# A change to a kernel

A Trainium2 kernel in Tile. Each change is traced through the code before it is run; then its result is given, and at the end why.

## The inputs

From the reference program:

~~~python
D_MODEL = 1024
BATCH = 1
SEQ = 1024
DEPTH = 1
N_MEM = 256
EPS = 1e-6
HEAD_DIM = 64
DIL_PATTERNS = ((128, 1), (512, 4), (2048, 16))
N_GROUPS = len(DIL_PATTERNS)
ATTN_SLOTS = 4
ATTN_HEADS = N_GROUPS * ATTN_SLOTS
ATTN_WIDTH = ATTN_HEADS * HEAD_DIM
ATTN_OUT = ATTN_SLOTS * HEAD_DIM
ROT_DIM = HEAD_DIM // 4
ROPE_THETA = 500000.0
CONV_WIDTH = 768
CONV_K = 3
MEM_HEADS = 4
MEM_HEAD_DIM = 128
MEM_WIDTH = MEM_HEADS * MEM_HEAD_DIM
N_BRANCH = 3
IN_SIZES = (ATTN_WIDTH, ATTN_WIDTH, ATTN_WIDTH, CONV_WIDTH, CONV_WIDTH, CONV_WIDTH,
            MEM_WIDTH, N_BRANCH * D_MODEL)
IN_COLS = sum(IN_SIZES)
IN_SPLITS = tuple(int(c) for c in np.cumsum(IN_SIZES)[:-1])
N_EXPERT_GROUPS = 4
EXPERTS_PER_GROUP = 8
N_EXPERTS = N_EXPERT_GROUPS * EXPERTS_PER_GROUP
TOP_K = 2
EXPERT_FF = 512
MOE_BLOCK = 256
kernel_name = 'hybrid_dilated_conv_mem_hmoe_block'
~~~

The reference program's inputs, by name, type and shape:

~~~text
x: float32 [1, 1024, 1024]
mem: float32 [1, 256, 1024]
positions: int32 [1, 1024]
g_mix: float32 [1, 1024]
g_mem: float32 [1, 1024]
w_in: float32 [1, 1024, 8192]
g_qn_attn: float32 [1, 64]
g_kn_attn: float32 [1, 64]
w_conv: float32 [1, 3, 768]
w_mem_kv: float32 [1, 1024, 1024]
g_qn_mem: float32 [1, 128]
g_kn_mem: float32 [1, 128]
w_proj_attn: float32 [1, 256, 1024]
w_proj_conv: float32 [1, 768, 1024]
w_proj_mem: float32 [1, 512, 1024]
w_out: float32 [1, 1024, 1024]
g_ffn: float32 [1, 1024]
w_router_group: float32 [1, 1024, 4]
b_router_group: float32 [1, 4]
w_router_expert: float32 [1, 1024, 32]
b_router_expert: float32 [1, 32]
w_gate: float32 [1, 32, 1024, 512]
w_up: float32 [1, 32, 1024, 512]
w_down: float32 [1, 32, 512, 1024]
~~~

## The kernel

This version passes the check below. Parts that the changes do not touch are left out, as marked.

~~~python
import math
from fractions import Fraction
from contextlib import ExitStack
import numpy as np
import concourse.bass as bass
import concourse.tile as tile
from concourse import mybir
from concourse.masks import make_identity
from concourse._compat import with_exitstack
F32 = mybir.dt.float32
F32R = mybir.dt.float32r
BF = mybir.dt.bfloat16
I32 = mybir.dt.int32
U32 = mybir.dt.uint32
AF = mybir.ActivationFunctionType
OP = mybir.AluOpType
# ... lines 17 to 19 left out
P = 128
S = 1024
D = 1024
NT = S // P
KT = D // P
# ... lines 25 to 32 left out
NE = 32
# ... lines 34 to 39 left out
class WStream:
    def __init__(self, nc, raw, hl, raw_bufs, hl_bufs):
# ... lines 42 to 44 left out
        self.n_raw = self.n_split = self.n_done = 0
    def add(self, shape, loads):
        self.specs.append((shape, loads))
        return len(self.specs) - 1
    def _load(self):
        i = self.n_raw
# ... lines 51 to 59 left out
        self.n_raw += 1
    def _split(self):
        i = self.n_split
        while self.n_raw <= i:
            self._load()
        r = self.raws.pop(i)
        n = r.shape[1]
        t = self.hl.tile([P, 2, 512], F32R, name="whl", tag="whl")
        self.nc.scalar.activation(t[:, 0, :n], r, AF.Copy)
        self.nc.vector.tensor_tensor(t[:, 1, :n], r, t[:, 0, :n].bitcast(F32), OP.subtract)
        self.parts[i] = t
        self.n_split += 1
        while self.n_raw < min(len(self.specs), self.n_split + self.raw_bufs):
            self._load()
    def start(self):
        while self.n_raw < min(len(self.specs), self.raw_bufs):
            self._load()
    def get(self, i):
        while self.n_split <= i:
            assert self.n_split < self.n_done + self.hl_bufs
            self._split()
        return self.parts[i]
    def done(self, i, k=1):
        assert i == self.n_done
        self.n_done += 1
        self.parts.pop(i)
        self.pump(k)
    def pump(self, k=1):
        while k > 0 and self.n_split < min(len(self.specs), self.n_done + self.hl_bufs):
            self._split()
            k -= 1
# ... lines 91 to 98 stand in the diff
        while True:
            for k, (t, _, fn) in enumerate(self.q):
                if all_ or t <= self.t:
                    self.q.pop(k)
                    fn()
# ... lines 104 to 118 stand in the diff
                      w_conv, w_mem_kv, g_qn_mem, g_kn_mem, w_proj_attn, w_proj_conv,
                      w_proj_mem, w_out, g_ffn, w_rg, b_rg, w_re, b_re, w_gate, w_up, w_down,
                      out):
    nc = tc.nc
    ctx.enter_context(tc.manual_schedule())
# ... lines 124 to 131 left out
    bigA = ctx.enter_context(tc.tile_pool(name="bigA", bufs=4))
    bigB = ctx.enter_context(tc.tile_pool(name="bigB", bufs=4))
    r8 = ctx.enter_context(tc.tile_pool(name="r8", bufs=6))
    m8 = ctx.enter_context(tc.tile_pool(name="m8", bufs=2))
    mm = ctx.enter_context(tc.tile_pool(name="mm", bufs=4, space=PSUM))
    tr = ctx.enter_context(tc.tile_pool(name="tr", bufs=2, space=PSUM))
    sm = ctx.enter_context(tc.tile_pool(name="sm", bufs=2, space=PSUM))
# ... lines 139 to 145 stand in the diff
        return bigA.tile([P, 2, 1024], dt, name=name, tag="a8")
    def b8(name, dt=F32):
        return bigB.tile([P, 2, 1024], dt, name=name, tag="b8")
    def bank(name="mmb"):
        return mm.tile([P, 512], F32, name=name, tag="mm")
# ... lines 151 to 154 left out
    def st(shape, name, dt=F32, bufs=None):
        return small.tile(shape, dt, name=name, tag=name, **({"bufs": bufs} if bufs else {}))
    def bc_rows(ap, n):
        return bass.AP(tensor=ap.tensor, offset=ap.offset, ap=[[0, P], [1, n]])
    def rsqrt(ss, n, inv_d):
        a = st([P, n], f"rq_a{n}")
        nc.vector.tensor_scalar(a, ss, inv_d, EPS, op0=OP.mult, op1=OP.add)
        y = st([P, n], f"rq_y{n}")
        nc.vector.tensor_scalar(y.bitcast(I32), a.bitcast(I32), -0.5, float(0x5F3759DF),
                                op0=OP.mult, op1=OP.add)
        t = st([P, n], f"rq_t{n}")
# ... lines 166 to 170 left out
    def rsqrt_pool(ss, n, inv_d):
        a, y, t = (st([P, n], f"rp_{c}{n}", bufs=1) for c in "ayt")
        nc.gpsimd.tensor_scalar(a, ss, inv_d, EPS, op0=OP.mult, op1=OP.add)
        nc.gpsimd.tensor_scalar(y.bitcast(I32), a.bitcast(I32), -0.5, float(0x5F3759DF),
# ... lines 175 to 183 left out
        nc.tensor.matmul(ps, lhsT=lh, rhs=rh, start=first, stop=False)
        nc.tensor.matmul(ps, lhsT=lh, rhs=rl, start=False, stop=False)
        nc.tensor.matmul(ps, lhsT=ll, rhs=rh, start=False, stop=last)
    def split(hi, lo, src, g=None):
        if g is None:
            nc.scalar.activation(hi, src, AF.Copy)
            nc.vector.tensor_tensor(lo, src, hi.bitcast(F32), OP.subtract)
        else:
            nc.scalar.activation(hi, src, AF.Copy, scale=g)
            nc.vector.scalar_tensor_tensor(lo, src, g, hi.bitcast(F32), op0=OP.mult, op1=OP.subtract)
# ... lines 194 to 252 left out
    hT = [r8.tile([P, 2, S], F32R, name=f"hT{k}", tag="r8") for k in range(6)]
# ... lines 254 to 275 left out
    at = ExitStack()
    atc = at.enter_context(tc.tile_pool(name="atc", bufs=1))
# ... lines 278 to 302 left out
    def rope_tables():
# ... lines 304 to 309 left out
        for j in range(8):
            nc.gpsimd.tensor_scalar(ang[:, :, j], pf, float(inv[j]), None, op0=OP.mult)
        two_pi = Fraction(62831853071795864769252867665590057683943387987502, 10 ** 49)
        MAGIC = 1.5 * 2.0 ** 23
        def parts(unit, bits, n):
            c, rem = [], unit
            for _ in range(n):
                q = Fraction(2) ** (math.floor(math.log2(float(rem))) - bits + 1)
                v = int(rem / q) * q
                c.append(float(v))
# ... lines 320 to 326 left out
        def turns(n, a, unit):
            nc.gpsimd.tensor_scalar(n, a, float(1 / unit), MAGIC, op0=OP.mult, op1=OP.add)
# ... lines 329 to 348 left out
        def sines():
            nc.vector.tensor_scalar(tt, ang, -1.0, None, op0=OP.mult)
            nc.vector.tensor_tensor(tt, ang, tt, OP.max)
            hp = float(np.float32(math.pi / 2))
            nc.vector.tensor_scalar(tt, tt, -1.0, hp, op0=OP.mult, op1=OP.add)
            nc.vector.tensor_scalar(tt, tt, float(math.pi / 2 - hp), None, op0=OP.add)
# ... lines 355 to 358 left out
    jp = atc.tile([P, 256], F32, name="jp")
    maskI = atc.tile([P, 256], F32, name="maskI")
    maskE = atc.tile([P, 128], F32, name="maskE")
    mask3 = atc.tile([P, 128], F32, name="mask3")
# ... lines 363 to 369 stand in the diff
    nc.gpsimd.dma_start(gqk[:, 1], bc_rows(g_kn_attn, HD))
    def att_consts():
        nc.gpsimd.iota(jp, pattern=[[1, 256]], base=0, channel_multiplier=-1,
                       allow_small_or_imprecise_dtypes=True)
# ... lines 374 to 377 left out
        nc.gpsimd.iota(par, pattern=[[1, 128]], base=128, channel_multiplier=-1)
        nc.vector.tensor_scalar(par, par, 1, None, op0=OP.bitwise_and)
        nc.vector.tensor_scalar(mask3, par, 0.0, None, op0=OP.is_equal)
        for m_ in (maskI, maskE, mask3):
            nc.vector.tensor_scalar(m_, m_, -1.0, -NEG, op0=OP.add, op1=OP.mult)
# ... lines 383 to 393 stand in the diff
        sq = smb("sq")
        nc.scalar.activation(sq, ps, AF.Square)
        ss = st([P, 8], "ss8")
        nc.vector.tensor_reduce(ss, sq.rearrange("p (h d) -> p h d", d=HD), AX.X, OP.add)
        y = rsqrt(ss, 8, 1.0 / HD)
        qn = atp.tile([P, 8, HD], F32, name="qn", tag="qn", bufs=3)
        nc.vector.tensor_tensor(qn, ps.rearrange("p (h d) -> p h d", d=HD),
                                y[:, :, None].to_broadcast([P, 8, HD]), OP.mult)
        qv = qn.rearrange("p (s h) d -> p s h d", s=2)
        nc.gpsimd.tensor_tensor(qv, qv, gqk[:, :, None, :].to_broadcast([P, 2, 4, HD]), OP.mult)
# ... lines 404 to 406 left out
        for o_, c in ((rA, 0), (rB, 1)):
            for s in range(2):
                nc.gpsimd.tensor_tensor(o_[:, :, s], rot[:, :, s],
                                        cs[:, c, t][:, None, :].to_broadcast([P, 8, 8]), OP.mult)
        nc.gpsimd.tensor_tensor(rot[:, :, 0], rA[:, :, 0], rB[:, :, 1], OP.subtract)
        nc.gpsimd.tensor_tensor(rot[:, :, 1], rA[:, :, 1], rB[:, :, 0], OP.add)
        def tp():
            if t == 0:
                qT[g], kT[g] = a8("qT"), a8("kT")
# ... lines 416 to 420 left out
            L = S // dil
            for c, dst in ((0, qT[g]), (1, kT[g])):
                for pr in range(2):
# ... lines 424 to 426 left out
                    if c == 0:
                        nc.scalar.activation(d, src, AF.Copy)
# ... lines 429 to 431 left out
        E.later(4 if t == 0 else lag.get(t, 3), tp)
    def qk_units(g):
        def unit(t):
            def u():
# ... lines 436 to 440 left out
                ps = bank()
                for kt in range(KT):
                    w = ws.get(W["qk", g][kt])
                    mm3(ps, hcols(kt, slice(t * P, (t + 1) * P)), (w[:, 0], w[:, 1]),
# ... lines 445 to 550 left out
    def softmax_unit(ps, nh, nk, mask, qt, h0, g):
        pt = atp.tile([P, 512], F32, name="pt", tag="pt", bufs=4)
        sg = statg[g]
        for h in range(nh):
            c = slice(h * nk, (h + 1) * nk)
            nc.vector.tensor_tensor_reduce(out=pt[:, c], in0=ps[h], in1=mask, scale=1.0,
                                           scalar=-3e38, op0=OP.add, op1=OP.max,
                                           accum_out=sg[:, qt, 0, h0 + h:h0 + h + 1])
        nb = st([P, 4], "nb")
        nc.vector.tensor_scalar(nb[:, :nh], sg[:, qt, 0, h0:h0 + nh], -0.125, None, op0=OP.mult)
        for h in range(nh):
            c = slice(h * nk, (h + 1) * nk)
            nc.scalar.activation(pt[:, c], pt[:, c], AF.Exp, bias=nb[:, h:h + 1], scale=0.125,
                                 accum_out=sg[:, qt, 1, h0 + h:h0 + h + 1])
        return pt
    def pT_of(pt):
# ... lines 567 to 570 left out
        nc.scalar.activation(r, p, AF.Copy)
        return r
    def att_units(g):
        dil = DILS[g]
        L = S // dil
# ... lines 576 to 578 left out
        og[g] = b8(f"og{g}")
        ov = og[g].rearrange("p a (i r) -> p a r i", r=dil)
        sel = lambda T_, h: T_[(h % 2) * 64:(h % 2 + 1) * 64, h // 2]
        def four():
            b_ = [bank(), bank()]
            return [b_[h % 2][:, (h // 2) * P:(h // 2 + 1) * P] for h in range(4)]
        def interior(r, i0, kt0, qt, pr):
            t0_ = r * L + i0
            def u():
                ps = [bank()[:, :256] for _ in range(2)]
# ... lines 589 to 594 left out
                def pv():
                    r_ = pT_of(pt)
                    def fin():
                        po = smb("po")
                        for h in range(2):
                            for kb in range(2):
                                c = (2 * h + kb) * P
                                nc.tensor.matmul(
                                    po[h * 64:(h + 1) * 64, :P],
                                    lhsT=v[:, kt0 + kb, (2 * pr + h) * 64:(2 * pr + h + 1) * 64],
# ... lines 605 to 611 stand in the diff
            base = r * L
            def u():
                ps = four()
                for h in range(4):
                    for s, (i0, kt_) in enumerate(((L - 64, kt_hi), (0, kt_lo))):
                        nc.tensor.matmul(ps[h][s * 64:(s + 1) * 64],
                                         lhsT=sel(q, h)[:, base + i0:base + i0 + 64],
# ... lines 619 to 621 left out
                def pv():
                    r_ = pT_of(pt)
                    def fin():
# ... lines 625 to 630 left out
                                    lhsT=v[:, kt_, h * 64:(h + 1) * 64],
                                    rhs=r_[:, h * P + s * 64:h * P + s * 64 + 64],
                                    start=True, stop=True)
                        pv_ = po[:, :256].rearrange("p (a c) -> p a c", a=2)
# ... lines 635 to 641 stand in the diff
            def u():
                ps = four()
                for h in range(4):
                    nc.tensor.matmul(ps[h],
# ... lines 646 to 648 left out
                def pv():
                    r_ = pT_of(pt)
                    def fin():
                        po = smb("po")
                        for h in range(4):
                            nc.tensor.matmul(
                                po[(h % 2) * 64:(h % 2 + 1) * 64, (h // 2) * P:(h // 2 + 1) * P],
                                lhsT=v[:, T, h * 64:(h + 1) * 64], rhs=r_[:, h * P:(h + 1) * P],
                                start=True, stop=True)
# ... lines 658 to 664 stand in the diff
            for s in range(7):
                for pr in range(2):
                    interior(0, 64 + 128 * s, s, s, pr)
            edge(0, 7, 0, 7)
# ... lines 669 to 692 left out
    def att_group(g, before, fillers, at):
        statg[g] = st([P, NT, 2, 4], "statg", bufs=2)
        for u in qk_units(g):
            E.unit(u)
        for u in before:
            E.unit(u)
        units = att_units(g)
        for i, u in enumerate(units):
            while at and at[0] == i:
                E.unit(fillers.pop(0))
                at.pop(0)
            E.unit(u)
        for u in fillers:
            E.unit(u)
        E.later(4, lambda: put_stats(g))
# ... lines 708 to 723 left out
        nc.scalar.activation(ee, ee, AF.Exp, scale=0.125)
# ... lines 725 to 730 left out
    def combine(ftp, ee, sel, oT1):
        fT = ftp.tile([12, S], F32, name="fT")
        for hf in range(2):
# ... lines 734 to 737 left out
            nc.scalar.activation(fT[:, hf * 512:(hf + 1) * 512], p[:12], AF.Copy)
        for pr in range(2):
            oT[pr] = b8("oT0", F32R) if pr == 0 else oT1
            for hf in range(2):
                def u(pr=pr, hf=hf):
                    o = slice(hf * 512, (hf + 1) * 512)
                    for g in range(3):
                        ps = bank()
# ... lines 746 to 751 left out
                    split(oT[pr][:, 0, o], oT[pr][:, 1, o], og[0][:, pr, o])
                E.later(1 + 2 * pr + hf, u)
    merged = []
    def gate_steps(chunks, jj, o, last, cuts=()):
        pg = bank()
# ... lines 757 to 767 left out
    def proj_mm(chunks, nk, zT, jj, o, last):
        pp = bank()
# ... lines 770 to 777 left out
    halves = [(jj, hf, slice(hf * 512, (hf + 1) * 512), jj == 1 and hf == 1)
              for jj in range(2) for hf in range(2)]
    def gate0(cb, jj, hf, o, last, raw=False, cuts=()):
# ... lines 781 to 784 left out
        def end():
            pg = next(g)
            if len(merged) <= cb:
                E.flush()
                merged.append(a8("merged"))
# ... lines 790 to 796 stand in the diff
        return [step] * len(cuts) + [end]
    def proj0(cb, jj, hf, o, last):
        def u():
            pp = proj_mm([W["proj0"][cb]], 2, oT, jj, o, last)
            m_ = merged[cb][:, jj, o]
            nc.vector.tensor_tensor(m_, pp, m_, OP.mult)
            ws.pump()
        E.unit(u)
    def project(b, nk, zT, tp_, mid=None, gates={}):
        for cb in range(4):
            gch, pch = W["proj", b][cb]
            for jj, hf, o, last in halves:
                def u(jj=jj, hf=hf, o=o, last=last, cb=cb, gch=gch, pch=pch):
                    pg = gates.pop((cb, jj, hf), None) or gate_mm(gch, jj, o, last)
                    sg = tp_.tile([P, 512], F32, name="sg", tag="sg")
                    nc.scalar.activation(sg, pg, AF.Sigmoid)
# ... lines 813 to 815 left out
                    m_ = merged[cb][:, jj, o]
                    nc.vector.tensor_tensor(sg, pp, sg, OP.mult)
                    nc.gpsimd.tensor_tensor(m_, m_, sg, OP.add)
                    ws.pump()
                E.unit(u)
# ... lines 821 to 832 left out
    att_group(1, v2[:4], v2[4:] + [mem_kv(k_, m_) for k_ in ("mk", "mv") for m_ in range(2)],
# ... lines 834 to 837 left out
    for u in sum(g0[4:6], []):
        E.unit(u)
    at.close()
    with tc.tile_pool(name="oT1p", bufs=1) as o1p:
        oT1 = o1p.tile([P, 2, S], F32R, name="oT1")
        with tc.tile_pool(name="ftp", bufs=1) as ftp:
            ee, sel = group_weights(ftp)
            for u in sum(g0[6:10], []):
                E.unit(u)
# ... lines 847 to 853 stand in the diff
        zT = [b8(f"zT{j}", F32R) for j in range(4)]
        zT += [zp.tile([P, 2, S], F32R, name=f"zT{j}", tag=f"zT{j}") for j in range(4, 6)]
        with tc.tile_pool(name="cvp", bufs=1) as cv:
            up = cv.tile([P, S + 2], F32, name="up")
            nc.vector.memset(up[:, 0:1], 0.0)
            nc.vector.memset(up[:, S + 1:S + 2], 0.0)
            for j in range(6):
                cxs = {}
                def cpart(s, hf, j=j):
                    ps = bank()
                    o = slice(hf * 512, (hf + 1) * 512)
# ... lines 865 to 871 left out
                    if s == 0:
                        cxs[hf] = cv.tile([P, 512], F32, name="cx", tag="cx", bufs=2)
                        nc.scalar.activation(cxs[hf], ps, AF.Copy)
# ... lines 875 to 877 left out
                    else:
                        y = cv.tile([P, 512], F32, name="yc", tag="cx", bufs=2)
                        nc.scalar.activation(y, up[:, hf * 512:hf * 512 + 512], AF.Copy,
                                             scale=wc[:, j, 0:1])
# ... lines 882 to 886 left out
                        split(zT[j][:, 0, o], zT[j][:, 1, o], y)
                    ws.pump(2)
                for s in (0, 2, 1):
                    for hf in range(2):
                        E.unit(lambda s=s, hf=hf: cpart(s, hf))
        with tc.tile_pool(name="pjc", bufs=2) as pj:
# ... lines 893 to 897 left out
    kvs = mp.tile([P, 2 * D], F32, name="kvs")
    nc.gpsimd.dma_start(kvs, kv_d)
    kmT = kvs[:, 0:D].rearrange("p (h m) -> p h m", h=4)
    vm = kvs[:, D:2 * D].rearrange("p (k c) -> p k c", k=2)
# ... lines 902 to 908 left out
        ps = bank()
# ... lines 910 to 926 left out
    def mem_s(t, qm):
# ... lines 928 to 938 left out
        def softmax():
            dns = []
            for hp in range(2):
                pt = mpt.tile([P, 512], F32, name="mpP", tag="mpP", bufs=4)
                dn = st([P, 2], "mdn")
                for h in range(2):
                    c = slice(h * 256, (h + 1) * 256)
                    nc.scalar.activation(pt[:, c], sps[hp][:, c], AF.Exp, bias=nbs[hp][:, h:h + 1],
                                         scale=msc, accum_out=dn[:, h:h + 1])
# ... lines 948 to 982 left out
    for t in range(NT + 3):
        def u(t=t):
# ... lines 985 to 988 left out
            if carry:
                mem_pv(*carry.pop())
# ... lines 991 to 993 left out
            soft = mem_s(a, qm) if qm is not None else None
# ... lines 995 to 1000 left out
            if b >= 0:
                mem_pv(b, 0, r_)
                carry.append((b, 1, mem_pT(b, 1)))
# ... lines 1004 to 1008 left out
        E.unit(u)
    mem_pv(*carry.pop())
    mps.close()
    def msplit(t):
        m_ = m8.tile([P, 2, KT, P], F32R, name="mt", tag="m8")
        for cb in range(4):
            c = slice(2 * cb, 2 * cb + 2)
            split(m_[:, 0, c], m_[:, 1, c], merged[cb][:, :, t * P:(t + 1) * P])
        return m_
# ... lines 1018 to 1020 left out
    post = ctx.enter_context(tc.tile_pool(name="post", bufs=1, side="right"))
    iob = post.tile([P, P], BF, name="iob")
    iot = post.tile([P, NE], F32, name="iot")
    tri = post.tile([P, P], BF, name="tri")
    ones = post.tile([P, P], BF, name="ones")
    pcol = post.tile([P, 1], F32, name="pcol")
    aux = post.tile([P, NT, 9], BF, name="aux")
    base = post.tile([P, 9], BF, name="base")
    prio = post.tile([P, 4], F32, name="prio")
    xe = [post.tile([P, D], F32, name=f"xe{i}") for i in range(2)]
    wts = post.tile([P, 2, NT], F32, name="wts")
    pos = post.tile([P, NT, NE], F32, name="pos")
# ... lines 1033 to 1039 stand in the diff
    br = post.tile([P, 36], F32, name="br")
    wr = op_.tile([P, KT, 36], F32, name="wr")
    gfT = op_.tile([P, KT], F32, name="gfT")
    gffn = op_.tile([P, D], F32, name="gffn")
    def router_loads():
# ... lines 1045 to 1049 left out
        nc.gpsimd.dma_start(gffn, bc_rows(g_ffn, D))
    def router_consts():
        nc.gpsimd.tensor_tensor(wr, wr, gfT[:, :, None].to_broadcast([P, KT, 36]), OP.mult)
        nc.gpsimd.memset(ones, 1.0)
        nc.gpsimd.memset(base, 0.0)
        nc.gpsimd.memset(base[:, 1:2], 0.5)
        for t_ in xe:
            nc.gpsimd.memset(t_, 0.0)
        nc.gpsimd.iota(jq[:, 0], pattern=[[1, P]], base=0, channel_multiplier=-1,
                       allow_small_or_imprecise_dtypes=True)
        nc.gpsimd.iota(jq[:, 1], pattern=[[1, P]], base=1, channel_multiplier=0,
                       allow_small_or_imprecise_dtypes=True)
        nc.gpsimd.tensor_copy(iob, jq[:, 1])
        nc.gpsimd.tensor_scalar(iot, jq[:, 1, :NE], -1.0, None, op0=OP.add)
        nc.gpsimd.tensor_scalar(tri, jq[:, 0], 0.0, None, op0=OP.is_ge)
        nc.gpsimd.tensor_scalar(pcol, jq[:, 0, 0:1], -1.0, None, op0=OP.mult)
        nc.gpsimd.tensor_copy(aux[:, :, 0], pcol.to_broadcast([P, NT]))
        nc.gpsimd.tensor_scalar(aux[:, :, 1], iot[:, :NT], -64.0, None, op0=OP.add)
        nc.gpsimd.tensor_scalar(prio, iot[:, 0:4], -1.0, 4.0, op0=OP.mult, op1=OP.add)
    E.later(4, router_loads)
    E.later(6, router_consts)
    project(2, 4, omT, pj, first_split, mgates)
    pjs.close()
    gu_v = [w.rearrange("e (p a) f -> e p (a f)", a=8) for w in (w_gate, w_up)]
    dn_v = w_down.rearrange("e (p a) d -> e p (a d)", a=4)
    class XStream:
# ... lines 1076 to 1082 stand in the diff
            if kind == "dn":
                return i
            self.chunks += [(i, 0), (i, 1)]
# ... lines 1086 to 1092 stand in the diff
            self.n_raw += 1
        def ahead(self):
            while self.n_raw < min(len(self.specs), self.n_rel + self.n_ahead):
                self.load()
        def piece(self, i):
            while self.n_raw <= i:
                self.load()
            return self.raws[i]
        def release(self, i):
            self.raws.pop(i)
            self.n_rel += 1
            self.ahead()
        def split(self, eng=None):
            r, h = self.chunks[self.n_split]
            src = self.piece(r)[:, h]
            t = c8.tile([P, 2, 1024], F32R, name="xhl", tag="xhl")
            nc.scalar.activation(t[:, 0], src, AF.Copy)
            (eng or nc.vector).tensor_tensor(t[:, 1], src, t[:, 0].bitcast(F32), OP.subtract)
            self.parts[self.n_split] = t
            self.n_split += 1
            if h == 1:
                self.release(r)
        def get(self, i):
            while self.n_split <= i:
                self.split()
            return self.parts[i]
        def done(self, i):
            assert i == self.n_done
            self.n_done += 1
            self.parts.pop(i)
            for _ in range(2):
# ... lines 1124 to 1130 stand in the diff
                              for i in range(2)], [])
    def plan_dn(e):
        XW["d", e] = [xs_.add("dn", dn_v[e][:, i * 2048:(i + 1) * 2048]) for i in range(2)]
    for e in range(NE):
        plan_gu(0, e)
# ... lines 1136 to 1141 left out
    plan_dn(NE - 1)
    class Routing:
        def __init__(self, pool):
            T = lambda name, sh, dt=F32: pool.tile(sh, dt, name=name)
# ... lines 1146 to 1149 left out
            self.M = T("Mh", [P, 2, NT, NE], BF)
            self.gmx = T("gmx", [P, NT])
            self.oh = T("oh", [P, NT, 4])
            self.em = None
        def top2(self, a, b):
            n = b - a
            b4, b48 = [P, n, 4], [P, n, 4, 8]
            l_, oh, em, gmx = lg[:, a:b], self.oh[:, a:b], self.em[:, a:b], self.gmx[:, a:b]
            bl = [P, n, 36]
            nc.vector.tensor_tensor(l_, l_, rsx[:, a:b, None].to_broadcast(bl), OP.mult)
            nc.vector.tensor_tensor(l_, l_, br[:, None, :].to_broadcast(bl), OP.add)
            nc.vector.tensor_reduce(gmx, l_[:, :, 0:4], AX.X, OP.max)
            nc.vector.tensor_tensor(oh, l_[:, :, 0:4], gmx[:, :, None].to_broadcast(b4), OP.is_ge)
            nc.vector.tensor_tensor(oh, oh, prio[:, None, :].to_broadcast(b4), OP.mult)
            gp = st([P, n], f"gp{n}", bufs=1)
            nc.vector.tensor_reduce(gp, oh, AX.X, OP.max)
            nc.vector.tensor_tensor(oh, oh, gp[:, :, None].to_broadcast(b4), OP.is_equal)
            nc.vector.tensor_scalar(oh, oh, -2.0 * NEG, NEG, op0=OP.mult, op1=OP.add)
            nc.vector.tensor_tensor(em, l_[:, :, 4:36].rearrange("p t (g e) -> p t g e", g=4),
                                    oh[:, :, :, None].to_broadcast(b48), OP.min)
# ... lines 1170 to 1176 left out
            for c in range(2):
                nc.vector.tensor_tensor(self.M[:, c, a:b], iot[:, None, :NE].to_broadcast([P, n, NE]),
                                        self.idf[:, a:b, c][:, :, None].to_broadcast([P, n, NE]),
                                        OP.is_equal)
            nc.vector.tensor_tensor(self.M[:, 0, a:b], self.M[:, 0, a:b], self.M[:, 1, a:b], OP.add)
        def ranks(self):
            M = self.M
            ps = smb("rank")
            rk = ps[:, :256].rearrange("p (t e) -> p t e", e=NE)
            nc.tensor.matmul(ps[:, :256], lhsT=tri, rhs=M[:, 0].rearrange("p t e -> p (t e)"),
                             start=True, stop=False)
            for i in range(NT - 1):
                nc.tensor.matmul(rk[:, i + 1:], lhsT=ones,
                                 rhs=M[:, 0, i][:, None, :].to_broadcast([P, NT - 1 - i, NE]),
                                 start=False, stop=(i == NT - 2))
            nc.vector.tensor_copy(aux[:, :, 2], self.idf[:, :, 0])
            nc.vector.tensor_tensor(pos, rk, M[:, 0], OP.mult)
        def rest(self):
            T = lambda name, sh: st(sh, name, bufs=1)
            pc = smb("count")
            for i in range(NT):
                nc.tensor.matmul(pc[:, :NE], lhsT=ones, rhs=self.M[:, 0, i], start=(i == 0),
                                 stop=(i == NT - 1))
            gd = T("gd", [P, NT, 4])
            nc.vector.tensor_tensor(gd, lg[:, :, 0:4], self.gmx[:, :, None].to_broadcast([P, NT, 4]),
                                    OP.subtract)
            nc.scalar.activation(self.ge, gd, AF.Exp)
            nc.vector.memset(nx, 0.0)
            for m_ in range(1, S // CAP):
                nc.vector.scalar_tensor_tensor(nx, pc[:, :NE], float(CAP * m_), nx, op0=OP.is_gt,
                                               op1=OP.add)
            tot = T("tot", [P, 1])
            nc.vector.tensor_reduce(tot, nx, AX.X, OP.add)
            nc.vector.tensor_copy(toti, tot)
            pg = T("pg", [P, NT])
            nc.vector.tensor_reduce(pg, self.ge, AX.X, OP.add)
            nc.vector.reciprocal(pg, pg)
            e2 = T("e2", [P, NT])
            nc.vector.tensor_tensor(e2, self.m8[:, :, 1], self.m8[:, :, 0], OP.subtract)
            nc.scalar.activation(e2, e2, AF.Exp)
            rs = T("rs", [P, NT])
            nc.vector.tensor_scalar(rs, e2, 1.0, None, op0=OP.add)
            nc.vector.reciprocal(rs, rs)
            nc.vector.tensor_tensor(wts[:, 0], pg, rs, OP.mult)
            nc.vector.tensor_tensor(wts[:, 1], wts[:, 0], e2, OP.mult)
            r = T("wrem", [P, 2, NT])
            nc.vector.tensor_copy(r, wts)
            for k in range(3):
                part = aux[:, :, 3 + 2 * k:5 + 2 * k].rearrange("p t c -> p c t")
                nc.vector.tensor_copy(part, r)
# ... lines 1227 to 1234 stand in the diff
            R = pool.tile([P, P], BF, name="R", tag="R", bufs=8)
            engs[i % len(engs)].tensor_scalar(R, iob, pos[:, i, e:e + 1], None, op0=OP.is_equal)
            RT[e].append(R)
    def pick_weight(w, c, flag):
        s2 = st([P, 2], "pw2", bufs=1)
        nc.vector.tensor_tensor(s2, c[:, 5:7], c[:, 7:9], OP.add)
        nc.vector.tensor_tensor(s2, s2, c[:, 3:5], OP.add)
        nf = st([P, 1], "pwn", bufs=1)
# ... lines 1243 to 1272 stand in the diff
            in_offset=bass.IndirectOffsetOnAxis(ap=idx[:, e:e + 1], axis=0),
            bounds_check=S - 1, oob_is_err=False)
    lg = post.tile([P, NT, 36], F32, name="lg")
    ssx = post.tile([P, NT, 2], F32, name="ssx")
    rsx = post.tile([P, NT], F32, name="rsx")
    x1 = [b8("x1") for _ in range(4)]
    for i in range(4):
        nc.sync.dma_start(x1[i], x[2 * i * P:2 * (i + 1) * P].rearrange("(a p) d -> p a d", p=P))
    def scale_rows(t, y):
        h2 = H2.pop(t)
        nc.scalar.activation(h2, h2, AF.Copy, scale=y)
        nc.scalar.dma_start(hbuf[t * P:(t + 1) * P], h2)
    H2 = {}
    def tail(t, hf):
        xr = x1[t // 2][:, t % 2]
        o = slice(hf * 512, (hf + 1) * 512)
        last = late.get("tile")
# ... lines 1290 to 1295 stand in the diff
                H2[t] = last[:, 0]
            else:
                H2[t] = op_.tile([P, D], F32, name="h2", tag="h2", bufs=2)
            nc.gpsimd.tensor_tensor(H2[t], xr, gffn, OP.mult)
        def norm(t0_):
            n = t + 1 - t0_
            ss = st([P, n], f"ss{n}")
            nc.vector.tensor_tensor(ss, ssx[:, t0_:t + 1, 0], ssx[:, t0_:t + 1, 1], OP.add)
            y = rsqrt(ss, n, 1.0 / D)
            nc.vector.tensor_copy(rsx[:, t0_:t + 1], y)
            def scale():
                for i in range(n):
                    scale_rows(t0_ + i, y[:, i:i + 1])
            return scale
        def tp():
# ... lines 1311 to 1315 left out
            for a in range(4):
                nc.tensor.transpose(p[:, a * P:(a + 1) * P],
                                    xr[:, hf * 512 + a * P:hf * 512 + (a + 1) * P], ident)
            nc.scalar.activation(xT, p, AF.Copy)
# ... lines 1320 to 1330 left out
    route = Routing(post)
    late = {}
    for hf in range(2):
        for t in range(NT):
            def u(t=t, hf=hf):
                nxt = (hf, t + 1) if t + 1 < NT else (hf + 1, 0)
                if nxt[0] < 2:
                    mts[nxt] = msplit(nxt[1])
                m_ = mts.pop((hf, t))
                ps = bank()
                for kt in range(KT):
                    w = ws.get(W["out", hf][kt])
                    mm3(ps, (m_[:, 0, kt], m_[:, 1, kt]), (w[:, 0], w[:, 1]),
# ... lines 1344 to 1346 left out
                    if kt == 2 and "tp" in late:
                        late["lgt"] = late.pop("tp")()
                    if kt == 5 and "lgt" in late:
                        late.pop("lgt")()
                        if "scale" in late:
                            late.pop("scale")()
                            if (hf, t) == (1, NT - 1):
                                while xs_.n_raw < 10:
                                    xs_.load(nc.scalar)
                xr = x1[t // 2][:, t % 2, hf * 512:(hf + 1) * 512]
                nc.vector.tensor_tensor(xr, ps, xr, OP.add)
# ... lines 1358 to 1360 left out
                if hf == 1 and t == 6:
                    late["scale"] = norm(6)
                    route.em = late["tile"][:, 1, 512:768].rearrange("p (t g e) -> p t g e", t=NT, g=4)
                    route.top2(0, 4)
                elif hf == 1 and t == 7:
                    late["norm"] = norm
                elif hf == 1 and t % 2:
                    late["scale"] = norm(t - 1)
                ws.pump()
                if (hf, t) == (0, 1):
                    for _ in range(6):
                        xs_.load()
            E.unit(u)
    E.flush()
# ... lines 1375 to 1377 left out
    c8 = c8s.enter_context(tc.tile_pool(name="c8", bufs=XHL))
    moe = c8s.enter_context(tc.tile_pool(name="moe", bufs=1))
    lgt = late["tp"]()
    for _ in range(2):
        xs_.split(nc.gpsimd)
    late["norm"](7)()
    lgt()
# ... lines 1385 to 1394 stand in the diff
    XT, G, ACT_, AT = {}, {}, {}, {}
    def xeT(e):
        v = xe[e % 2].rearrange("p (c a) -> p a c", a=KT)
        t = m8.tile([P, 2, KT, P], F32R, name="xT", tag="m8")
        for q in range(2):
            p = trb()
            for a in range(4):
                nc.tensor.transpose(p[:, a * P:(a + 1) * P], v[:, 4 * q + a], ident)
            pv = p.rearrange("p (a c) -> p a c", a=4)
            split(t[:, 0, 4 * q:4 * q + 4], t[:, 1, 4 * q:4 * q + 4], pv)
        XT[e] = t
    def proj_e(k, e, mid=None):
        ps = bank()
        t = XT[e]
        for a in range(KT):
            if a == 4 and mid:
                mid()
            ch = XW["gu"[k], e][a // 2]
            w = xs_.get(ch)
            c = slice((a % 2) * 512, (a % 2 + 1) * 512)
            mm3(ps, (t[:, 0, a], t[:, 1, a]), (w[:, 0, c], w[:, 1, c]), a == 0, a == KT - 1)
            if a % 2:
                xs_.done(ch)
        return ps
    def gate_e(e):
        ps = proj_e(0, e, (lambda: actT_e(e - 1)) if e else None)
        G[e] = moe.tile([P, EFF], F32, name="gs", tag="gs")
        nc.scalar.activation(G[e], ps, AF.Silu)
    def up_e(e):
        ps = proj_e(1, e)
        ACT_[e] = G.pop(e)
        nc.vector.tensor_tensor(ACT_[e], ps, ACT_[e], OP.mult)
        XT.pop(e)
    def actT_e(e):
        v = ACT_.pop(e).rearrange("p (c a) -> p a c", a=4)
# ... lines 1430 to 1432 left out
        t = moe.tile([P, 4, P], F32, name="aT", tag="aT")
        nc.scalar.activation(t, p.rearrange("p (a c) -> p a c", a=4), AF.Copy)
        AT[e] = t
    def down_e(e):
        t = AT.pop(e)
        ps = [bank(), bank()]
        for i in range(2):
            pc_ = XW["d", e][i]
            w = xs_.piece(pc_)
            for a in range(2):
                for h in range(2):
# ... lines 1444 to 1525 stand in the diff
        op_ = ov.enter_context(tc.tile_pool(name="ovf", bufs=1))
        T = lambda name, sh, dt=F32: op_.tile(sh, dt, name=name)
        cum = T("cum", [P, NE])
        cu2 = T("cu2", [P, NE])
        nc.vector.tensor_copy(cum, nx)
        for k_ in (1, 2, 4, 8, 16):
            nc.vector.tensor_copy(cu2, cum)
            nc.vector.tensor_tensor(cum[:, k_:], cu2[:, k_:], cu2[:, :NE - k_], OP.add)
        xo = T("o_xe", [P, D])
        nc.gpsimd.memset(xo, 0.0)
        acc = T("o_acc", [P, D])
# ... lines 1537 to 1543 left out
        with tc.For_i(0, n_ovf, 1):
            lt = T("o_lt", [P, NE])
# ... lines 1546 to 1548 left out
            oh = T("o_oh", [P, NE])
            nc.vector.tensor_scalar(oh, iot[:, :NE], eb[:, 0:1], None, op0=OP.is_equal)
            nc.vector.tensor_tensor(lt, cum, nx, OP.subtract)
            nc.vector.tensor_tensor(lt, lt, oh, OP.mult)
# ... lines 1553 to 1555 left out
            nc.vector.tensor_scalar(bs, bs, float(CAP), float(CAP), op0=OP.mult, op1=OP.add)
            pe_ = T("o_pe", [P, NT, NE])
            nc.vector.tensor_tensor(pe_, pos, oh[:, None, :].to_broadcast([P, NT, NE]), OP.mult)
# ... lines 1559 to 1562 left out
            nc.tensor.matmul(ps[:, 0:9], lhsT=ones, rhs=base, start=True, stop=False)
            for i in range(NT):
                R = op_.tile([P, P], BF, name="o_R", tag="o_R", bufs=2)
                nc.vector.tensor_scalar(R, iob, pc_[:, i:i + 1], None, op0=OP.is_equal)
                nc.tensor.matmul(ps[:, 0:9], lhsT=R, rhs=aux[:, i], start=False, stop=(i == NT - 1))
            t1 = T("o_t1", [P, 1])
            t2 = T("o_t2", [P, 1])
            sl = T("o_sl", [P, 9])
            nc.vector.tensor_copy(sl, ps[:, 0:9])
            nc.vector.scalar_tensor_tensor(t1, sl[:, 1:2], float(P), sl[:, 0:1], op0=OP.mult,
                                           op1=OP.add)
            gi = T("o_gi", [P, 1], I32)
            nc.vector.tensor_copy(gi, t1)
            nc.vector.tensor_tensor(t2, sl[:, 2:3], eb, OP.not_equal)
# ... lines 1577 to 1583 left out
            nc.gpsimd.indirect_dma_start(
                out=acc, out_offset=None, in_=out,
                in_offset=bass.IndirectOffsetOnAxis(ap=gi[:, 0:1], axis=0),
                bounds_check=S - 1, oob_is_err=False)
            nc.gpsimd.indirect_dma_start(
                out=xo, out_offset=None, in_=hbuf,
                in_offset=bass.IndirectOffsetOnAxis(ap=gi[:, 0:1], axis=0),
                bounds_check=S - 1, oob_is_err=False)
# ... lines 1592 to 1598 left out
            def rows(src, h, n):
                t = m8.tile([P, 2048], F32, name="o_w", tag="m8")
                nc.gpsimd.indirect_dma_start(
                    out=t, out_offset=None, in_=src,
                    in_offset=bass.IndirectOffsetOnAxis(ap=wi[:, h:h + 1], axis=0),
                    bounds_check=NE * P * 2 - 1, oob_is_err=False)
                return t.rearrange("p (a f) -> p a f", a=n)
            gu = []
# ... lines 1607 to 1646 left out
def kernel(**inputs):
# ... lines 1648 to 1652 left out
    for name in _INS:
        a = np.ascontiguousarray(inputs[name])
        arrays[f"in_{name}_dram"] = a
        args.append(nc.dram_tensor(f"in_{name}_dram", a.shape, mybir.dt.from_np(a.dtype),
                                   kind="ExternalInput").ap())
    for i, (shape, dtype) in enumerate(_OUTS):
        dt = mybir.dt.from_np(np.dtype(dtype))
        args.append(nc.dram_tensor(f"out_{i}_dram", shape, dt, kind="ExternalOutput").ap())
# ... lines 1661 to 1664 left out
~~~

## The check

Each version is built for the chip and then run in the instruction-level simulator with its race detector on. The run must end, and the outputs must be finite and agree with the reference within bounds. A version can fail by a data race, a semaphore race, a deadlock, NaN or inf, wrong values, a read of memory that it has not written, or a refusal by the build. The simulator fills memory that was never written with NaN and refuses most reads of bytes that still belong to an earlier tile. Tile gives a tile its slot at its first write; tiles of one tag take their slots in the order in which the code first writes them, while other ready work may be reordered; a deadlock over slots is found when the kernel is built. The race detector takes semaphore waits and drains, with what follows from them, as order. Queue order serves between TensorE's matmuls and transposes, except in the row-tile case below; on another engine it does not order a compute instruction's write after an earlier compute instruction's read, whatever the distance. It also counts as data races, when nothing orders them, two engines on one PSUM bank and 32-partition quadrant, reads included; two matmuls from different row tiles of one tiling mode into one bank and quadrant; and two Pool instructions in which different Q7 cores both read or both write the same 16 partitions, the cores being counted from each operand's start partition. A wait on an engine's compute instruction covers its earlier compute instructions. Most reads of SBUF or PSUM bytes last written under another tensor's name are refused, padding included.

## Change 1, to the kernel above

~~~diff
--- before.py
+++ after.py
@@ -91,8 +91,7 @@
 class Emit:
     def __init__(self):
         self.t = 0
-        self.q = []
-        self.hooks = []
+        self.q, self.a = [], []
     def later(self, n, fn):
         self.q.append((self.t + n, len(self.q), fn))
     def _due(self, all_=False):
@@ -104,15 +103,19 @@
                     break
             else:
                 return
+    def ahead(self, n, fn):
+        self.a.append((self.t + n, fn))
     def unit(self, fn):
+        while self.a and self.a[0][0] <= self.t:
+            self.a.pop(0)[1]()
         fn()
         self.t += 1
         self._due()
-        for h in self.hooks:
-            h()
     def flush(self):
-        while self.q:
+        while self.q or self.a:
             self.t += 1
+            while self.a:
+                self.a.pop(0)[1]()
             self._due()
 @with_exitstack
 def tile_hybrid_block(ctx, tc, x, mem, positions, g_mix, g_mem, w_in, g_qn_attn, g_kn_attn,
@@ -139,7 +142,6 @@
     dram = ctx.enter_context(tc.tile_pool(name="dram", bufs=1, space=DRAM))
     stat_d = dram.tile([S, 3, 8], F32, name="stat_d")
     hbuf = dram.tile([S, D], F32, name="hbuf")
-    ybuf = dram.tile([2 * S, D], F32, name="ybuf")
     kv_d = dram.tile([P, 2 * D], F32, name="kv_d")
     E = Emit()
     def a8(name, dt=F32):
@@ -363,7 +365,6 @@
     mtmp = atc.tile([P, 256], F32, name="mtmp")
     par = atc.tile([P, 128], I32, name="par")
     gkm = atc.tile([P, MH], F32, name="gkm")
-    zero = atc.tile([P, 256], F32, name="zero")
     wc = const.tile([P, 6, 3], F32, name="wc")
     gqk = atc.tile([P, 2, HD], F32, name="gqk")
     nc.gpsimd.dma_start(gqk[:, 0], bc_rows(g_qn_attn, HD))
@@ -383,11 +384,8 @@
         nc.gpsimd.dma_start(gkm, bc_rows(g_kn_mem, MH))
         for kk in range(3):
             nc.gpsimd.dma_start(wc[:, :, kk], w_conv[0, kk].rearrange("(j p) -> p j", p=P))
-        nc.gpsimd.memset(zero, 0.0)
         nc.scalar.activation(st([P, 1], "nb1", bufs=1), ident[:, 0:1], AF.Exp)
-        for i in range(2 * S // P):
-            nc.sync.dma_start(ybuf[i * P:(i + 1) * P].rearrange("p (a c) -> p a c", a=4),
-                              zero[:, None, :].to_broadcast([P, 4, 256]))
+    PVLAG = (2, 2, 2)
     qT, kT, vv, statg = {}, {}, {}, {}
     def qk_chain(g, t, ps):
         dil = DILS[g]
@@ -605,7 +603,7 @@
                                     rhs=r_[:, c:c + P], start=(kb == 0), stop=(kb == 1))
                         nc.vector.tensor_copy(ov[:, pr, r, i0:i0 + P], po[:, :P])
                     E.later(1, fin)
-                E.later(3, pv)
+                E.ahead(PVLAG[g], pv)
                 ws.pump()
             units.append(u)
         def edge(r, kt_hi, kt_lo, qt):
@@ -635,7 +633,7 @@
                         nc.vector.tensor_copy(ov[:, :, r, L - 64:L], pv_[:, :, :64])
                         nc.vector.tensor_copy(ov[:, :, r, 0:64], pv_[:, :, 64:])
                     E.later(1, fin)
-                E.later(3, pv)
+                E.ahead(PVLAG[g], pv)
                 ws.pump()
             units.append(u)
         def diag(T):
@@ -658,7 +656,7 @@
                         nc.vector.tensor_copy(ov[:, :, T, :],
                                               po[:, :256].rearrange("p (a i) -> p a i", a=2))
                     E.later(1, fin)
-                E.later(3, pv)
+                E.ahead(PVLAG[g], pv)
                 ws.pump()
             units.append(u)
         if g == 0:
@@ -790,7 +788,7 @@
             m_ = merged[cb][:, jj, o]
             if raw:
                 nc.scalar.activation(m_, pg, AF.Copy)
-                E.later(12, lambda: nc.scalar.activation(m_, m_, AF.Sigmoid))
+                E.later(40, lambda: nc.scalar.activation(m_, m_, AF.Sigmoid))
             else:
                 nc.scalar.activation(m_, pg, AF.Sigmoid)
             ws.pump()
@@ -847,7 +845,7 @@
             combine(ftp, ee, sel, oT1)
             for u in sum(g0[10:], []):
                 E.unit(u)
-            assert not E.q
+            assert not (E.q or E.a)
         for g_ in gate_units:
             proj0(*g_)
     with tc.tile_pool(name="zp", bufs=1) as zp:
@@ -1033,7 +1031,7 @@
     toti = post.tile([P, 1], I32, name="toti")
     nx = post.tile([P, NE], F32, name="nx")
     idx = post.tile([P, NE], I32, name="idx")
-    yrow = post.tile([P, NE], I32, name="yrow")
+    lw = post.tile([P, NE], F32, name="lw")
     ops = ExitStack()
     op_ = ops.enter_context(tc.tile_pool(name="op", bufs=1, side="right"))
     jq = op_.tile([P, 2, P], F32, name="jq")
@@ -1076,7 +1074,7 @@
         def __init__(self, ahead, bufs):
             self.n_ahead, self.bufs = ahead, bufs
             self.specs, self.raws, self.chunks, self.parts = [], {}, [], {}
-            self.n_raw = self.n_rel = self.n_split = self.n_done = 0
+            self.n_raw = self.n_rel = self.n_split = self.n_done = self.n_gu = 0
         def add(self, kind, src):
             self.specs.append((kind, src))
             i = len(self.specs) - 1
@@ -1086,7 +1084,10 @@
             return [len(self.chunks) - 2, len(self.chunks) - 1]
         def load(self, queue=nc.sync):
             kind, src = self.specs[self.n_raw]
-            pool, tag = (r8, "r8") if kind == "gu" else (bigA, "a8")
+            pool, tag = (bigA, "a8")
+            if kind == "gu":
+                pool, tag = (r8, "r8") if self.n_gu % 10 < 6 else (bigB, "b8")
+                self.n_gu += 1
             t = pool.tile([P, 2, 1024], F32, name="xw", tag=tag)
             queue.dma_start(t.rearrange("p a f -> p (a f)"), src)
             self.raws[self.n_raw] = t
@@ -1124,7 +1125,7 @@
                 if self.n_split < min(len(self.chunks), self.n_done - 1 + self.bufs):
                     self.split()
     XHL = 6
-    xs_ = XStream(10, XHL)
+    xs_ = XStream(14, XHL)
     XW = {}
     def plan_gu(k, e):
         XW["gu"[k], e] = sum([xs_.add("gu", gu_v[k][e][:, i * 2048:(i + 1) * 2048])
@@ -1227,8 +1228,6 @@
                 if k < 2:
                     nc.vector.tensor_tensor(r, r, part, OP.subtract)
     RT = {}
-    LAST = (NE - 2, NE - 1)
-    REL, LW = {}, {}
     def slot_rows(pool, e, engs):
         RT[e] = []
         for i in range(NT):
@@ -1243,30 +1242,22 @@
         nc.vector.tensor_scalar(nf, flag, -1.0, 1.0, op0=OP.mult, op1=OP.add)
         nc.vector.tensor_tensor(nf, nf, s2[:, 0:1], OP.mult)
         nc.vector.scalar_tensor_tensor(w, flag, s2[:, 1:2], nf, op0=OP.mult, op1=OP.add)
-    def slots(e):
+    def slots(e, weights=True, rows=True):
         v = smb("slots")
-        n = 9 if e in LAST else 3
-        nc.tensor.matmul(v[:, :n], lhsT=ones, rhs=base[:, :n], start=True, stop=False)
+        o, n = (0 if rows else 2), (9 if weights else 2)
+        nc.tensor.matmul(v[:, o:n], lhsT=ones, rhs=base[:, o:n], start=True, stop=False)
         for i, R in enumerate(RT.pop(e)):
-            nc.tensor.matmul(v[:, :n], lhsT=R, rhs=aux[:, i, :n], start=False, stop=(i == NT - 1))
+            nc.tensor.matmul(v[:, o:n], lhsT=R, rhs=aux[:, i, o:n], start=False, stop=(i == NT - 1))
         es = slice(e, e + 1)
         c = st([P, 9], "slc", bufs=1)
-        nc.vector.tensor_copy(c[:, :n], v[:, :n])
-        nc.vector.scalar_tensor_tensor(idx[:, es], c[:, 1:2], float(P), c[:, 0:1], op0=OP.mult,
-                                       op1=OP.add)
-        t1 = st([P, 1], "sl1", bufs=1)
-        t2 = st([P, 1], "sl2", bufs=1)
-        nc.vector.scalar_tensor_tensor(t1, c[:, 1:2], float(P), c[:, 0:1], op0=OP.mult, op1=OP.add)
-        nc.vector.tensor_tensor(t2, c[:, 2:3], iot[:, es], OP.not_equal)
-        if e in LAST:
-            rel = st([P, NT], "rel", bufs=2)
-            nc.vector.tensor_scalar(rel, iot[:, :NT], -float(P), 1.0, op0=OP.mult, op1=OP.add)
-            nc.vector.tensor_scalar(rel, rel, t1[:, 0:1], None, op0=OP.add)
-            w = st([P, 1], "lw", bufs=2)
-            pick_weight(w, c, t2)
-            REL[e], LW[e] = rel, w
-            return
-        nc.vector.scalar_tensor_tensor(yrow[:, es], t2, float(S), t1, op0=OP.mult, op1=OP.add)
+        nc.vector.tensor_copy(c[:, o:n], v[:, o:n])
+        if rows:
+            nc.vector.scalar_tensor_tensor(idx[:, es], c[:, 1:2], float(P), c[:, 0:1], op0=OP.mult,
+                                           op1=OP.add)
+        if weights:
+            t2 = st([P, 1], "sl2", bufs=1)
+            nc.vector.tensor_tensor(t2, c[:, 2:3], iot[:, es], OP.not_equal)
+            pick_weight(lw[:, es], c, t2)
     def gather(e):
         nc.gpsimd.indirect_dma_start(
             out=xe[e % 2], out_offset=None, in_=hbuf,
@@ -1290,6 +1281,7 @@
         sq = smb("sq")
         nc.scalar.activation(sq, xr[:, o], AF.Square, accum_out=ssx[:, t, hf:hf + 1])
         if hf == 1:
+            nc.sync.dma_start(out[t * P:(t + 1) * P], xr)
             if t == NT - 1:
                 H2[t] = m8.tile([P, 2, 1024], F32, name="late", tag="m8")[:, 0]
             elif t == NT - 2:
@@ -1385,10 +1377,10 @@
     route.top2(4, NT)
     route.ranks()
     slot_rows(moe, 0, (nc.vector, nc.vector, nc.vector, nc.gpsimd))
-    slots(0)
+    slots(0, weights=False)
     gather(0)
     slot_rows(moe, 1, (nc.vector,))
-    slots(1)
+    slots(1, weights=False)
     gather(1)
     for _ in range(XHL - 2):
         xs_.split()
@@ -1444,82 +1436,38 @@
                     nc.tensor.matmul(ps[h], lhsT=t[:, 2 * i + a], rhs=w[:, a, h * 512:(h + 1) * 512],
                                      start=(i == 0 and a == 0), stop=(i == 1 and a == 1))
             xs_.release(pc_)
-        if e in LAST:
-            y = c8.tile([P, 2, 1024], F32R, name="yhl", tag="xhl")
-            for h in range(2):
-                o = slice(h * 512, (h + 1) * 512)
-                split(y[:, 0, o], y[:, 1, o], ps[h], LW[e][:, 0:1])
-            YL[e] = y
-            return
         y = moe.tile([P, D], F32, name="ye", tag="ye", bufs=2)
         for h in range(2):
-            nc.scalar.activation(y[:, h * 512:(h + 1) * 512], ps[h], AF.Copy)
+            nc.scalar.activation(y[:, h * 512:(h + 1) * 512], ps[h], AF.Copy, scale=lw[:, e:e + 1])
         nc.gpsimd.indirect_dma_start(
-            out=ybuf, out_offset=bass.IndirectOffsetOnAxis(ap=yrow[:, e:e + 1], axis=0),
-            in_=y, in_offset=None, bounds_check=2 * S - 1, oob_is_err=False)
-    YL, OH = {}, {}
-    def token_rows(e):
-        OH[e] = c8.tile([P, 2, 1024], F32R, name="oh", tag="xhl")[:, 0]
-        for i in range(NT):
-            nc.gpsimd.tensor_scalar(OH[e][:, i * P:(i + 1) * P], iob, REL[e][:, i:i + 1], None,
-                                    op0=OP.is_equal)
-    Y2 = []
-    def load_y():
-        for t in range(NT):
-            y2 = r8.tile([P, 2, D], F32, name="y2", tag="r8")
-            nc.sync.dma_start(y2, ybuf.rearrange("(c t p) d -> t p c d", c=2, p=P)[t])
-            Y2.append(y2)
-    def rows_of(e):
+            out=out, out_offset=bass.IndirectOffsetOnAxis(ap=idx[:, e:e + 1], axis=0),
+            in_=y, in_offset=None, bounds_check=S - 1, oob_is_err=False, compute_op=OP.add)
+    def rows_of(e, nxt=None):
         if e < NE:
             slots(e)
             gather(e)
-        if e + 1 < NE:
-            slot_rows(moe, e + 1, (nc.gpsimd,))
+        nxt = e + 1 if nxt is None else nxt
+        if nxt < NE:
+            slot_rows(moe, nxt, (nc.gpsimd,))
+    xeT(0)
+    route.rest()
     slot_rows(moe, 2, (nc.gpsimd,))
-    xeT(0)
-    rows_of(2)
-    route.rest()
+    rows_of(2, nxt=0)
     for e in range(NE):
-        if e == NE - 1:
-            load_y()
         gate_e(e)
+        if e == 0:
+            slots(0, rows=False)
+            slot_rows(moe, 1, (nc.gpsimd,))
+            slots(1, rows=False)
+            slot_rows(moe, 3, (nc.gpsimd,))
         if e + 1 < NE:
             xeT(e + 1)
             rows_of(e + 3)
         if e:
             down_e(e - 1)
         up_e(e)
-    token_rows(NE - 2)
     actT_e(NE - 1)
-    token_rows(NE - 1)
-    def add_y(t, c, act):
-        o, y, w = x1[t // 2][:, t % 2], Y2[t][:, c], wts[:, c, t:t + 1]
-        if act:
-            nc.scalar.activation(y, y, AF.Copy, scale=w)
-            nc.gpsimd.tensor_tensor(o, o, y, OP.add)
-        else:
-            nc.vector.scalar_tensor_tensor(o, y, w, o, op0=OP.mult, op1=OP.add)
-    for t in range(3):
-        for c in range(2):
-            add_y(t, c, False)
     down_e(NE - 1)
-    for t in range(3, NT):
-        add_y(t, 0, True)
-    for t in range(NT):
-        o = x1[t // 2][:, t % 2]
-        if t >= 3:
-            add_y(t, 1, False)
-        for h in range(2):
-            c = slice(h * 512, (h + 1) * 512)
-            ps = bank()
-            k = 0
-            for e in LAST:
-                for part in range(2):
-                    nc.tensor.matmul(ps, lhsT=OH[e][:, t * P:(t + 1) * P], rhs=YL[e][:, part, c],
-                                     start=(k == 0), stop=(k == 2 * len(LAST) - 1))
-                    k += 1
-            nc.vector.tensor_tensor(o[:, c], o[:, c], ps, OP.add)
-        nc.sync.dma_start(out[t * P:(t + 1) * P], o)
     c8s.close()
     def overflow():
         ov = ExitStack()
~~~

### Trace

**Step 1. Hunks in order.**
- `Emit`: `hooks` goes. A list `a`, `ahead`, a pre-unit drain and a wider `flush` come.
- `ybuf` (DRAM), `zero` and the zeroing DMAs go. `PVLAG` comes.
- Three `E.later(3, pv)` become `E.ahead(PVLAG[g], pv)`, touching pt, pT, po.
- The raw-gate sigmoid delay goes from 12 to 40. The assert covers `E.a`.
- `yrow` (I32) becomes `lw` (F32), the same size.
- `XStream`: "gu" raws rotate over r8 (6 slots) and b8 (4). `n_ahead` goes from 10 to 14.
- `slots` gains column ranges. `LAST`, `REL`, `LW` go.
- `tail` writes `out` rows early. `down_e` scales by `lw` and scatter-adds into `out`. The final combine goes.

**Step 2. Is `pv` ever run with too few slots, or out of order?** A unit at time k appends `(k+2, pv)`. At the start of unit k+2, `self.a[0][0] <= self.t` holds, so pv(k) runs before fn(k+2). Live `pt` tiles: k and k+1, then k+2 after pv(k) has been written, which is under `bufs=4`. `fin` is queued for k+3 and runs in `_due` after unit k+2, before pv(k+1) at the start of unit k+3. Every lag is 2, so the head of `a` is always the earliest entry. Each `fin` still follows its own softmax. The filler lines that fill `v` are partly left out; `v2[:4]` are units placed before the group's attention units.

**Step 3. Can work remain queued when `at.close()` or the assert comes?** `flush` drains `a`, whose calls append to `q`, and loops until both are empty. pv and fin are now due earlier than before: pv before unit k+2 rather than after it. `put_stats` stays at 4, after the last unit's fin. The earlier schedule needs no more units before the pool closes.

**Step 4. Does the delay of 40 trip `assert not (E.q or E.a)`?** At one step per entry, entries 10 to 15 give few units, so 40 would not elapse by counting. But `end` runs `E.flush()` when `len(merged) <= cb`, including at the first entry of cb = 3. That flush runs every queued sigmoid whatever its due time. A raw entry after it would have had too few units even at 12. The choice of raw entries is left out, but on the printed lines those before that flush are drained by it. `m_` is read by `proj0` only after the assert.

**Step 5. `slots` by columns.** `slots(0, weights=False)` uses o=0, n=2: it writes v[:, 0:2], copies c[:, 0:2] and makes `idx`. Columns 3 to 8 of `aux` are not needed before `route.rest()`. `slots(0, rows=False)` uses 2:9 and reads c[:, 2:3], 3:5, 5:7, 7:9, all copied from v[:, 2:9], which `start=True` overwrote. No stale column is read. A full slot gives c1 = 64 + (t − 64) = t, and an empty one 64, so `idx` is 8192, beyond `S - 1`, and dropped. The weight selects parts 3+5+7 for a first choice and 4+6+8 for a second, using `aux[:, :, 2]`, written in `ranks`.

**Step 6. Order of RT keys.** After rest: `slot_rows(2)`, then `rows_of(2, nxt=0)` pops 2, gathers into xe[0] after `xeT(0)`, and builds RT[0]. In e = 0: pop 0, build 1, pop 1, build 3, `xeT(1)`, `rows_of(3)` pops 3, gathers into xe[1], and builds 4. In e = 1: pop 4. In e = 15: `rows_of(18)` pops 18 and builds 19. In e = 28: `rows_of(31)` pops 31 and builds nothing. Each set uses 8 R tiles with `bufs=8`, consumed before the next set is built. `lw[:, 0:1]` is written in iteration 0 and first read by `down_e(0)` in iteration 1.

**Step 7. The b8 reuse: is x1 still read?** x1 fills the four b8 slots. The removed `add_y` and final loop held x1 to the end; the printed later reads are now `tail` and its transposes. At (1, 7) specs up to 9 are loaded. Taking the plan as gate, up, gate, down, up (1136 to 1141 are left out), specs 8 and 9 are gu 6 and 7, in b8, over x1[0] and x1[1], whose tails come earlier. Specs 10 and 11 are loaded at the first release, after `late["tp"]()` has issued the last transposes. `queue.dma_start` fills the whole new tile, and Tile makes it wait for the old accessors, the `out` DMA among them.

**Step 8. Does a window of 14 fit?** gu tile j reuses the slot of gu j − 10. After the six prologue splits n_rel = 3 and n_raw = 17: ten gu and four dn tiles, a fit. After `up_e(0)` n_split = 13, n_rel = 6, n_raw = 20, and the dn tiles out are 6,7, 12,13, 18,19: six against four a8 slots. Is that a cycle? Load 18 on the sync queue waits for `down_e(0)`. That needs `gate_e(1)` (specs 4, 5) and `actT_e(0)`; splits meanwhile use specs 8 and 9. All were loaded earlier. Loads 20 and 21 queue behind and are needed only for expert 3.

A middle trip is the same: before `gate_e(e)`, D(e−1), D(e) and D(e+1) are out, and D(e−1) goes in `down_e(e-1)` without needing anything behind the blocked load. After it ten gu and four dn remain. The wait is finite; the tile takes its slot at first write, so the later-written release can come first.

**Step 9. Scatter-add against the first write of `out`.** `out[t*P:(t+1)*P]` is written from full xr after both halves have been added. The Trainium skill's DMA page warns that an accumulate loses another write landing in between unless its semaphore is awaited. All are writes to the one tensor `out`, which Tile orders by WAW; successive experts touch the whole AP, so they are serialised also. Within one expert each token has one slot, so no index repeats, which the same page requires. It is issued from GpSimd, where accumulation belongs.

**Step 10. Other operands.** `scale=lw[:, e:e + 1]` is an fp32 [P,1] operand on ScalarE with a PSUM input and an SBUF output, which is legal. `ye` has two buffers, and the scatter's read is tracked. Empty rows are dropped, so their zero weights do not matter. Overflow tokens have pos above 128, match no slot, and are added later by `overflow`, which gathers `acc` from `out`; that read follows the scatters by RAW.

**Step 11. Weighing.** No certain fault was found. The riskiest new access is the scatter-add into `out`, closed by the tracked writes `out[t * P:(t + 1) * P], xr` and the scatters in sequence. The second risk is the six dn tiles over four a8 slots, closed by the last reads in `down_e`, which depend on nothing behind the waiting load. The forecast is a pass, with remaining doubt on slot handling at build.

Verdict before the run: it passes the check (chance of passing: 72 in 100).

### Result

The version passed the check.

## Why change 1 passed

A near version deadlocked:

~~~text
DeadlockException: Deadlock detected!
Tile R_10098 (needed by I-10099, InstTensorScalarPtr from kernel.py::1235) is waiting for a slot of tag 'R' (without tag= or offset=, a tile's tag is its name) of pool 'moe' (bufs=8); all of that tag's slots are held by R_10044, R_10046, R_10048, R_10050, R_10052, R_10054, R_10056, R_10058.
Tile xw_10201 (needed by I-10202, InstDMACopy from kernel.py::1092) is waiting for a slot of tag 'a8' of pool 'bigA' (bufs=4); all of that tag's slots are held by xw_9758, xw_9760, xw_9762, xw_9764.
If the tiles on a line above must be live at the same time, raise bufs= for their tag or give some of them another tag.
[cut]
~~~

From that version to this one:

~~~diff
--- before.py
+++ after.py
@@ -1443,19 +1443,22 @@
             out=out, out_offset=bass.IndirectOffsetOnAxis(ap=idx[:, e:e + 1], axis=0),
             in_=y, in_offset=None, bounds_check=S - 1, oob_is_err=False, compute_op=OP.add)
-    def rows_of(e):
+    def rows_of(e, nxt=None):
         if e < NE:
             slots(e)
             gather(e)
-        if e + 1 < NE:
-            slot_rows(moe, e + 1, (nc.gpsimd,))
-    slot_rows(moe, 2, (nc.gpsimd,))
+        nxt = e + 1 if nxt is None else nxt
+        if nxt < NE:
+            slot_rows(moe, nxt, (nc.gpsimd,))
     xeT(0)
     route.rest()
-    rows_of(2)
+    slot_rows(moe, 2, (nc.gpsimd,))
+    rows_of(2, nxt=0)
     for e in range(NE):
         gate_e(e)
-        if e < 2:
-            slot_rows(moe, e, (nc.gpsimd,))
-            slots(e, rows=False)
+        if e == 0:
+            slots(0, rows=False)
+            slot_rows(moe, 1, (nc.gpsimd,))
+            slots(1, rows=False)
+            slot_rows(moe, 3, (nc.gpsimd,))
         if e + 1 < NE:
             xeT(e + 1)
~~~

The easiest place to break is tag `R` of pool `moe`: eight slots, and each `slot_rows` call takes all eight (NT = 8). The rule comes from the check and the code: under `tc.manual_schedule()` each engine keeps its written order, so a set's `slots` readers must not stand on TensorE behind readers that need a later set, whose first write waits for the slots.

The passing order keeps this. `rows_of(2, nxt=0)` pops set 2 and builds set 0. In iteration 0, `slots(0, rows=False)` pops it, set 1 is built and popped by `slots(1, rows=False)`, then set 3 is built and `rows_of(3)` pops it.

The near version's `rows_of(2)` built set 3 at once. Iteration 0 then called `slot_rows(moe, e, (nc.gpsimd,))` for set 0 while `slots(3)` stood later, in `rows_of(e + 3)`. The message fits: `R_10098`, likely the first tile of set 0, waits on eight held `R` tiles, likely set 3.

Its `a8` line is likely a consequence. A down-weight load may wait in the passing version too, but there `down_e` is reached and the slots come free once its matmuls have read the tiles. The order is protected by `nxt=0`, which keeps `rows_of(2)` from building set 3, together with the `if e == 0:` block, which finishes sets 0 and 1 before it builds set 3; the near version's set 1, built in iteration 1 after `rows_of(3)` had built set 4, would have met the same wait.

On a chip. No chip run of this version is shown, and a pass in the simulator leaves that open.

The trace in hindsight. The forecast was right. Step 6 decided it, counting eight `R` tiles per set and each set popped before the next; step 8 closed the `a8` wait.

Step 7 is short, not false, in "Specs 10 and 11 are loaded at the first release": n_rel is then 1, so `ahead` fills to 1 + 14 = 15, loading specs 10 to 14.

Step 8 is false in "splits meanwhile use specs 8 and 9": after `gate_e(1)` n_split is 17, so chunk 16, spec 10 on the plan it assumed, is split too. It was already loaded, so the closing stands.

Steps 7 and 8 rested on an unprinted plan order, step 4 on left-out gate entries, step 10 on CAP. The message speaks against that plan order: its four `a8` holders, `xw_9758` to `xw_9764`, are numbered like four loads in a row, whereas on the assumed plan gate and up loads lie between the down loads of two experts. Specs 6 to 9 are then likely all down tiles, which makes "specs 8 and 9 are gu 6 and 7" in step 7 and "6,7, 12,13" in step 8 likely false. The pass settles, for the simulator, the doubts over slots at build, the delay of 40 and the scatter-adds.

To carry over. When a change moves where a full-pool set of tiles is built, list each build and its last reader in written order, and check that no set's last reader depends on, or stands on its engine behind, work that needs a later set of that tag.
